# A change to a kernel

A Trainium2 kernel in raw Bass. Each change is traced through the code before it is run; then its result is given, and at the end why.

## The inputs

From the reference program:

~~~python
D_MODEL = 1024
BATCH = 1
SEQ = 2048
DEPTH = 1
DEC_BATCH = 8
DEC_SEQ = 4
PAST_LEN = 16384
PAGE_SIZE = 128
MIX_W = D_MODEL
MLSTM_W = MIX_W // 2
NH_M = 4
DV = MLSTM_W // NH_M
DK = DV // 2
CONV_CH = MIX_W - MLSTM_W
CONV_W = 3
D_FF = ((8 * D_MODEL + 3 * 256 - 1) // (3 * 256)) * 256
PLE_DIM = 256
CHUNK = 64
GATE_CAP = 15.0
EPS = 1e-6
PROJ_W = 2 * NH_M * DK + MLSTM_W + 2 * NH_M + MLSTM_W + 3 * CONV_CH
kernel_name = "hymba_mlstm_shortconv_decode_step"
_drawn_inputs = setup_inputs
def setup_inputs(seed: int = 0) -> dict:
    key = jax.random.key(seed)
    ks = jax.random.split(key, 24)
    nrm = jax.random.normal
    f32 = jnp.float32
    d = {}
    d["x_prompt"] = nrm(ks[0], (BATCH, SEQ, D_MODEL), f32)
    d["x_sample"] = nrm(ks[1], (DEC_BATCH, DEC_SEQ, D_MODEL), f32)
    d["p_prompt"] = nrm(ks[2], (DEPTH, BATCH, SEQ, PLE_DIM), f32)
    d["p_sample"] = nrm(ks[3], (DEPTH, DEC_BATCH, DEC_SEQ, PLE_DIM), f32)
    d["state_C"] = 0.5 * nrm(ks[4], (DEPTH, DEC_BATCH, NH_M, DK, DV), f32)
    d["state_n"] = 0.5 * nrm(ks[5], (DEPTH, DEC_BATCH, NH_M, DK), f32)
    d["state_m"] = 1.0 + 0.5 * nrm(ks[6], (DEPTH, DEC_BATCH, NH_M), f32)
    d["state_conv"] = nrm(ks[7], (DEPTH, DEC_BATCH, CONV_W - 1, CONV_CH), f32)
    d["g_mix"] = 1.0 + 0.02 * nrm(ks[8], (DEPTH, D_MODEL), f32)
    d["w_in"] = nrm(ks[9], (DEPTH, D_MODEL, PROJ_W), f32) * D_MODEL ** -0.5
    d["b_ig"] = 0.1 * nrm(ks[10], (DEPTH, NH_M), f32)
    d["b_fg"] = 3.0 + 0.1 * nrm(ks[11], (DEPTH, NH_M), f32)
    d["g_mh"] = 1.0 + 0.02 * nrm(ks[12], (DEPTH, MLSTM_W), f32)
    d["conv_w"] = nrm(ks[13], (DEPTH, CONV_W, CONV_CH), f32) * CONV_W ** -0.5
    d["w_out"] = nrm(ks[14], (DEPTH, MIX_W, D_MODEL), f32) * MIX_W ** -0.5
    d["g_ffn"] = 1.0 + 0.02 * nrm(ks[15], (DEPTH, D_MODEL), f32)
    d["w_gate"] = nrm(ks[16], (DEPTH, D_MODEL, D_FF), f32) * D_MODEL ** -0.5
    d["w_up"] = nrm(ks[17], (DEPTH, D_MODEL, D_FF), f32) * D_MODEL ** -0.5
    d["w_down"] = nrm(ks[18], (DEPTH, D_FF, D_MODEL), f32) * D_FF ** -0.5
    d["w_ple"] = nrm(ks[19], (DEPTH, PLE_DIM, D_MODEL), f32) * PLE_DIM ** -0.5
    d["g_ple"] = 1.0 + 0.02 * nrm(ks[20], (DEPTH, D_MODEL), f32)
    d["w_pg"] = nrm(ks[21], (DEPTH, D_MODEL, D_MODEL), f32) * D_MODEL ** -0.5
    d["g_final"] = 1.0 + 0.02 * nrm(ks[22], (D_MODEL,), f32)
    return d
def setup_inputs(seed=0):
    import zlib
    import numpy as np
    out = dict(_drawn_inputs(seed))
    spreads = {}
    factors = {'g_mh': 8.0, 'g_ffn': 5.001, 'g_ple': 7.965, 'g_final': 2.823}
    for name, (base, spread) in spreads.items():
        noise = np.random.default_rng([zlib.crc32(name.encode()), seed]).standard_normal(out[name].shape)
        drawn = base * np.exp(spread * noise) if base else spread * noise
        out[name] = __import__('jax').numpy.asarray(drawn.astype(out[name].dtype))
    for name, factor in factors.items():
        out[name] = (out[name] * factor).astype(out[name].dtype)
    return out
~~~

## The kernel

This version passes the check below. Parts that the changes do not touch are left out, as marked.

~~~python
from contextlib import ExitStack
import concourse.bass as bass
from concourse import mybir
ALU = mybir.AluOpType
ACT = mybir.ActivationFunctionType
F32 = mybir.dt.float32
F32R = mybir.dt.float32r
BF16 = mybir.dt.bfloat16
P = 128
D = 1024
KC = D // P
NH, DK, DV = 4, 64, 128
PAIRS = NH // 2
DFF = 2816
FFP = DFF // (2 * P)
PLE = 256
GATE_CAP = 15.0
EPS = 1e-6
NB_S, NT_S = 8, 4
TS = NB_S * NT_S
SEQ = 2048
TW = 704
NW_ = TW // 2
NTILE = 6
QSCALE = DK ** -0.5
NEG = -1e30
HI = 32
COL_G, COL_O = 2 * NH * DK + NH * DV, 2 * NH * DK + NH * DV + 2 * NH
COL_B = COL_O + NH * DV
COL_C = COL_B + 512
COL_H = COL_C + 512
RING = 5
CACHED = True
FOUR = True
AHEAD = 4
# ... lines 36 to 42 stand in the diff
IN_PAIRS = 12
IN_COLS = [0, 256, 512, 768, COL_C, COL_H, COL_O, COL_C + 256, COL_H + 256, COL_O + 256, COL_B, COL_B + 256]
IN_KINDS = ["q", "k", "v", "v", "C", "H", "o", "C", "H", "o", "B", "B"]
IN_HALF = [0, 0, 0, 0, 0, 0, 0, 1, 1, 1, 0, 1]
PRODUCTS = ("P1", "P6", "P5", "P7", "P2", "P4", "P3")
FOUR_PRODUCTS = ("P1", "P7", "P5", "P6", "P2", "P4", "P3")
FIRST_PRODUCTS = ("P1", "P5", "P2", "P6", "P7", "P4", "P3")
WEIGHT_OF = {"P1": "A11", "P2": "A12", "P3": "S4", "P4": "A22", "P5": "S1", "P6": "S2", "P7": "S3"}
OPERAND_OF = {"P1": 0, "P2": 1, "P3": 2, "P4": 3, "P5": 4, "P6": 5, "P7": 6}
SOURCES = {"in": (0, 4, 1, 2, 5, 6, 3), "out": (0, 4, 5, 6, 3), "ffn": (0, 4, 1, 2, 5, 6, 3), "pg": (4, 5, 6, 3)}
HIGHS = {"in": (0, 4, 1, 5, 6, 3, 2), "out": (0, 4, 1, 5, 6, 3, 2), "ffn": (0, 4, 1, 5, 6, 3, 2),
         "pg": (0, 4, 1, 5, 6, 3, 2)}
STAGES = ("in", "out", "ffn", "pg")
DUOS = [d for d, used in (((("out", 0), ("out", 1)), DUO_OUT), ((("gate", 0), ("up", 0)), DUO_FFN)) if used]
DUO_BANKS = {("out", 0): (0, 1, 2), ("out", 1): (3, 4, 5), ("gate", 0): (0, 1, 2), ("up", 0): (5, 3, 4)}
def in_duo(st, i):
    return any((st, i) in d for d in DUOS)
def counted(keys):
    return {k: i + 1 for i, k in enumerate(keys)}
class Super:
    def __init__(self, n):
        self.n = n
        self.sample = n == 2
        self.T = TW - TS if self.sample else TW
        self.N = self.T // 2
        self.TP = self.T - TS if self.sample else self.T
        self.row0 = TW * n
        self.tiles = [(t * P, min(P, self.T - t * P)) for t in range(NTILE)]
        self.nch = NTILE - 1 if self.sample else NTILE
        self.blocks = [slice(b * self.N, (b + 1) * self.N) for b in range(2)]
        self.events = {}
        base = 0
        if self.sample:
            self.events.update({1: ("scores", 5), 4: ("outputs", 5), 9: ("states", 0), 10: ("states", 1), 11: ("transposes", 5)})
            base = 11
        for c in range(self.nch):
            last = self.sample and c == self.nch - 1
            for kind, m in (("scores", 1), ("outputs", 4), ("transposes", 9 if last else 10)):
                self.events[base + 8 * c + m] = (kind, c)
        self.last_heads = 53 if self.sample else 52
        self.chunks = [c for m, (kind, c) in sorted(self.events.items()) if kind == "scores"]
    def event(self, m, kind):
        got = self.events.get(m)
        return got[1] if got and got[0] == kind else None
def down_before(p):
    return p // 2 if p % 2 and p < FFP - 1 else None
class Entry:
    def __init__(self, raw, src, total, first, prepared, kept, loaded):
        self.raw, self.src, self.total, self.first = raw, src, total, first
        self.prepared, self.kept, self.loaded = prepared, kept, loaded
        self.spare = None
def build(nc, x_prompt, x_sample, p_prompt, p_sample, state_C, state_n, state_m, state_conv, g_mix, w_in,
          b_ig, b_fg, g_mh, conv_w, w_out, g_ffn, w_gate, w_up, w_down, w_ple, g_ple, w_pg, g_final,
          y_prompt, y_sample, C_prompt, n_prompt, m_prompt, conv_prompt, C_sample, n_sample, m_sample,
          conv_sample):
    supers = [Super(0), Super(1), Super(2)]
    stored_x = [nc.dram_tensor(f"stored_x{n}", (P, KC, TW), F32, kind="Internal").ap() for n in range(3)]
    SLOT = TW * 4
    origin = (nc.sbuf_base + 31) // 32 * 32
    def at(name, shape, dt, offset):
        return nc.alloc_sbuf_tensor_at(name, shape, dt, offset=offset)
    wide = [at(f"wide{n}", [P, KC, TW], F32, origin + 8 * n * SLOT) for n in range(2)]
    xin = [at(f"xin{t}", [P, D], F32, origin + t * 4096) for t in range(NTILE)]
    qhi = at("qhi", [P, 7, 4, NW_], F32R, origin + 16 * SLOT)
    qlo = at("qlo", [P, 7, 4, NW_], F32R, origin + 30 * SLOT)
    qraw = at("qraw", [P, 7, 4, NW_], F32, origin + 30 * SLOT)
    R0 = origin + 44 * SLOT
    R = at("R", [P, KC, TW], F32, R0)
    hid = at("hid", [P, 2, 4, TW], F32R, R0)
    phi = at("phi", [P, 2, TW], F32R, R0)
    plo = at("plo", [P, 2, TW], F32R, R0 + 2 * SLOT)
    R23 = at("R23", [P, 4, NW_], F32, R0 + 2 * SLOT)
    R45 = at("R45", [P, 4, NW_], F32, R0 + 4 * SLOT)
    R67 = at("R67", [P, 4, NW_], F32, R0 + 6 * SLOT)
    G, LF, B, M, W, CS, EM, R1 = (R[:, n, :] for n in range(8))
    R1_high = at("R1_high", [P, TW], F32R, R0 + 2 * SLOT)
    R1_parts = at("R1_parts", [P, TW], F32R, R0 + 7 * SLOT)
    qw = R[:, 5:7, :]
    Cs = at("Cs", [P, PAIRS, NB_S, DV + 1], F32, R0)
    z0 = R0 + 8320
# ... lines 123 to 230 left out
    weight_parts = nc.dram_tensor("weight_parts", ((5 if KEEP_A11 else 4) * 42, P, 1024), F32, kind="Internal").ap()
# ... lines 232 to 256 left out
    def add_pairs(q, of, members, order, spares):
# ... lines 258 to 287 left out
        for j, n in enumerate(names):
            for m, (r, views, turn_) in enumerate(made):
                if n in views:
                    add_entry(r, views[n], turn_.get(n, 0), n == ("A11" if "A11" in views else "A12"))
                    if n in turn_ or KEEP_A11 and not stored and n == "A11":
                        keep_entry(of[m], n)
                else:
                    n_loads[0] += 1
                    entries.append(Entry(r, None, 0, False, None, None, kept_as[(of[m], n)]))
                    entries[-1].loads = n_loads[0]
# ... lines 298 to 303 left out
        add_pairs(q, [(st, i)], [(w, c0)], product_order(st, i), spares or {})
    def add_plain(src, ks, width, per, spares=None):
        r, buf = add_raw([(slice(0, ks * width), src)])
        v = buf[:, 0:ks * width].rearrange("p (k n) -> p k n", k=ks)
        for j, (k, n) in enumerate(per):
            add_entry(r, v[:, k, n], 0, j == 0)
            if spares and j in spares:
                add_spare(r, spares[j])
        end[r] = n_prepared[0]
    def banks_of(st, i):
        if in_duo(st, i):
            return DUO_BANKS[(st, i)]
        if st == "in":
            return (0, 1, 2, 6, 7) if i == 0 else (0, 1, 2, 6) if FOUR and i < 4 else (0, 1, 2)
        if st == "gate":
            return (0, 1, 2, 6, 7) if i == 0 else (0, 1, 2)
        if st == "up":
            return (3, 4, 5)
        if i == 0:
            return (0, 1, 2, 3, 4)
        return (0, 1, 2, 3) if FOUR else (3, 4, 5) if i % 2 else (0, 1, 2)
    def product_order(st, i):
        if in_duo(st, i):
            return FIRST_PRODUCTS
        return {5: FIRST_PRODUCTS, 4: FOUR_PRODUCTS, 3: PRODUCTS}[len(banks_of(st, i))]
    ALL4, ALL2 = slice(0, 4), slice(0, 2)
    def add_down(g, n=None):
        if g == 0:
            add_plain(w_down_v[:, 0:2, :], 2, D, [(ALL2, slice(256 * n, 256 * n + 256)) for n in range(4)])
            return
        for a in range(2):
            add_plain(w_down_v[:, 4 * g - 2:4 * g + 2, 512 * a:512 * a + 512], 4, 512,
                      [(ALL4, slice(P * j, P * j + P)) for j in range(4)], {1: n, 3: n + 1} if a and n is not None else None)
    for q in supers:
        for i in range(IN_PAIRS):
            add_pair(q.n, "in", i, w_in_v, IN_COLS[i])
            if i == 0:
                add_plain(w_in_v[:, :, COL_G:COL_G + P], 8, P, [(slice(0, 4), slice(0, P)), (slice(4, 8), slice(0, P))])
        if DUO_OUT:
            add_pairs(q.n, [("out", 0), ("out", 1)], [(w_out_v, 0), (w_out_v, 256)], FIRST_PRODUCTS, {})
        for i in range(2 if DUO_OUT else 0, 4):
            add_pair(q.n, "out", i, w_out_v, 256 * i)
        add_plain(w_ple_v[:, :, :], 2, D, [(ALL2, slice(256 * n, 256 * n + 256)) for n in range(4)])
        if DUO_FFN:
            add_pairs(q.n, [("gate", 0), ("up", 0)], [(w_gate_v, 0), (w_up_v, 0)], FIRST_PRODUCTS, {})
        for p in range(1 if DUO_FFN else 0, FFP):
            n = 4 * SPARE_PAIRS.index(p) if p in SPARE_PAIRS and not q.n else None
            add_pair(q.n, "gate", p, w_gate_v, 256 * p)
            if down_before(p) is not None:
                add_down(down_before(p), n)
            add_pair(q.n, "up", p, w_up_v, 256 * p, None if n is None else {0: n + 2, 2: n + 3})
        add_down(5)
        for i in range(4):
            add_pair(q.n, "pg", i, w_pg_v, 256 * i)
    RAWS = len(raws) // 3
    raw_end = [end[r] for r in range(len(raws))]
    entry_end = [0] * len(entries)
    written, drained = {}, {}
    operand_end = {}
    SOURCE = counted((q, st, i) for q in range(3) for st in STAGES for i in SOURCES[st])
    HIGH = counted((q, st, i) for q in range(3) for st in STAGES for i in HIGHS[st])
    LOW = counted((q, st, i) for q in range(3) for st in STAGES for i in HIGHS[st] if i != 2)
    LOW2 = counted((q, st) for q in range(3) for st in STAGES)
    STAGED = counted((q.n, c) for q in supers for c in q.chunks)
    SEQUENCE = [(st, i) for st, n in (("in", IN_PAIRS), ("out", 4)) for i in range(n)]
    SEQUENCE += [(w, p) for p in range(FFP) for w in ("gate", "up")] + [("pg", i) for i in range(4)]
    PAIR_NO = {(q, st, i): n + len(SEQUENCE) * q for q in range(3) for n, (st, i) in enumerate(SEQUENCE)}
    SILU = counted((q, p, x) for q in range(3) for p in range(FFP)
                   for x in (("11", "10", "01") if in_duo("gate", p) else ("1", "01")))
    HIDDEN = counted((q, p, c, b) for q in range(3) for p in range(FFP)
                     for c, b in (((1, None), (0, None)) if p < FFP - 1 else ((0, 0), (1, None), (0, 1))))
    PAIR_KEYS = [(q, st, i) for q in range(3) for st, i in SEQUENCE]
    BEFORE = {"in": "pg", "out": "in", "ffn": "out", "pg": "ffn"}
    def freed(q, st, i):
        if st == "in" and q == 0:
            return None
        return operand_end[(q - (st == "in"), BEFORE[st], i)]
    with ExitStack() as ctx:
        bank = [ctx.enter_context(nc.psum_tensor(f"bank{b}", [P, 512], F32)) for b in range(8)]
        def sem(name):
# ... lines 384 to 390 stand in the diff
        src_ready, high, low, low2 = sem("src_ready"), sem("high"), sem("low"), sem("low2")
        dve_own, pool_own, act_own = sem("dve_own"), sem("pool_own"), sem("act_own")
        x_in = [sem("x_in0"), sem("x_in1")]
        xin_in = [sem(f"xin_in{t}") for t in range(NTILE)]
        x_sq, x_root, x_stored = sem("x_sq"), sem("x_root"), sem("x_stored")
        rows_g, lf_abs, lf_soft, softcap, rows_made, rows_exp, parts_clear, parts_made = (
            sem(n) for n in ("rows_g", "lf_abs", "lf_soft", "softcap", "rows_made", "rows_exp", "parts_clear", "parts_made"))
        v_ready, staged_q, staged_qw = sem("v_ready"), sem("staged_q"), sem("staged_qw")
        sq_done, root_in, root_done, sigmoided = sem("sq_done"), sem("root_in"), sem("root_done"), sem("sigmoided")
        z_made, conv_made, gated, merged = sem("z_made"), sem("conv_made"), sem("gated"), sem("merged")
        states_in, batch_queries, batch_keys, states_made = (
            sem("states_in"), sem("batch_queries"), sem("batch_keys"), sem("states_made"))
        p_in, reload0, reload1, p_hi, p_lo = sem("p_in"), sem("reload0"), sem("reload1"), sem("p_hi"), sem("p_lo")
        x_out, res_sq, res_sum, res_mean, res_root = (sem(n) for n in ("x_out", "res_sq", "res_sum", "res_mean", "res_root"))
        e_sq, e_sum, e_mean, e_root, e_done = (sem(n) for n in ("e_sq", "e_sum", "e_mean", "e_root", "e_done"))
        silu_done, h_raw, h_hi, h_lo, x3 = (sem(n) for n in ("silu_done", "h_raw", "h_hi", "h_lo", "x3"))
        sig_done, x4 = sem("sig_done"), sem("x4")
        gain_in, y_sq, y_root, y_made = sem("gain_in"), sem("y_sq"), sem("y_root"), sem("y_made")
        y_out = [sem(f"y_out{p}") for p in range(3)]
        small_out, cs_out = sem("small_out"), sem("cs_out")
        rows_in, rows_split, rows_joined = sem("rows_in"), sem("rows_split"), sem("rows_joined")
        spare_in, spare_sums = sem("spare_in"), sem("spare_sums")
        ctx.enter_context(nc.allow_non_contiguous_dma(reason="gains, biases and small states"))
        block = ctx.enter_context(nc.Block())
        N_SMALL = 7
        def y_tile_no(q, t):
            return NTILE * q + t
        def last_read_of(q, i):
            return drained[(q, "in", i, "P2")], drained[(q, "in", i, "P3")]
        @block.tensor
        def _(pe):
            n_free, n_full, n_prod, n_entry = [0] * 8, [0] * 8, [0], [0]
            pe.wait_ge(consts_made, 1)
            def take(b):
                if n_free[b]:
                    pe.wait_ge(free[b], n_free[b])
                n_free[b] += 1
                return free[b], n_free[b]
            def filled(key, b, last):
                n_full[b] += 1
                last.then_inc(full[b], 1)
                written[key], drained[key] = (full[b], n_full[b]), (free[b], n_free[b])
            def multiplied(key, b, last):
                n_prod[0] += 1
                last.then_inc(prod, 1)
                written[key], drained[key] = (prod, n_prod[0]), (free[b], n_free[b])
            def skip_spares():
                while n_entry[0] < len(entries) and entries[n_entry[0]].spare is not None:
                    n_entry[0] += 1
            def entry_ready(e):
                w = entries[e]
# ... lines 442 to 448 stand in the diff
                else:
                    pe.wait_ge(low, LOW[(q.n, st, i)])
            def three(o, hi, lo, mh, ml, begins, ends):
                nc.tensor.matmul(o, hi, mh, start=begins, stop=False, skip_group_check=True)
                nc.tensor.matmul(o, hi, ml, start=False, stop=False, skip_group_check=True)
                return nc.tensor.matmul(o, lo, mh, start=False, stop=ends, skip_group_check=True)
            def product(q, st, i, name):
                banks = banks_of(st, i)
                a, b, c = banks[0:3]
                home = {"P1": a, "P2": a, "P5": b, "P3": b, "P6": c, "P7": c, "P4": c}
                begins = ["P1", "P5", "P6"]
                if in_duo(st, i):
                    home.update(P4=a)
                    begins += ["P4"]
                elif len(banks) > 3:
                    home.update(P7=banks[3], P4=banks[-1])
                    begins += ["P7", "P4"]
                stage = st if st in STAGES else "ffn"
                e, bk, op = n_entry[0], home[name], OPERAND_OF[name]
                hi = whi[e % RING][:, :].rearrange("p (k n) -> p k n", k=4)
                lo = wlo[e % RING][:, :].rearrange("p (k n) -> p k n", k=4)
                entry_ready(e)
                if (stage, i) in (("in", 0), ("out", 0), ("pg", 0)) or st == "gate" and i == 0:
                    operand_ready(q, stage, op)
                take(bk)
                o = bank[bk][:, 0:q.N]
                for k in range(4):
                    last = three(o, hi[:, k, :], lo[:, k, :], qhi[:, op, k, 0:q.N], qlo[:, op, k, 0:q.N],
                                 name in begins and k == 0, k == 3)
                multiplied((q.n, st, i, name), bk, last)
                operand_end[(q.n, stage, op)] = n_prod[0]
                entry_end[e] = n_prod[0]
                n_entry[0] += 1
                skip_spares()
            def pair(q, st, i, after, base):
                for j, name in enumerate(product_order(st, i)):
                    product(q, st, i, name)
                    after(base + j)
            def duo(q, one, two, after):
                for j, name in enumerate(FIRST_PRODUCTS):
                    product(q, *one, name)
                    after(2 * j)
                    product(q, *two, name)
                    after(2 * j + 1)
            def gates(q):
                e = n_entry[0]
                for n in range(2):
                    entry_ready(e + n)
                hi = [whi[(e + n) % RING][:, :].rearrange("p (k n) -> p k n", k=4) for n in range(2)]
                lo = [wlo[(e + n) % RING][:, :].rearrange("p (k n) -> p k n", k=4) for n in range(2)]
                for b, terms in enumerate((((0, 0), (1, 1)), ((0, 0), (0, 4), (1, 2)))):
                    bk = 6 + b
                    take(bk)
                    for m, (n, op) in enumerate(terms):
                        for k in range(4):
                            last = three(bank[bk][:, 0:q.N], hi[n][:, k, :], lo[n][:, k, :], qhi[:, op, k, 0:q.N],
                                         qlo[:, op, k, 0:q.N], m == 0 and k == 0, m == len(terms) - 1 and k == 3)
                    multiplied((q.n, "gates", b), bk, last)
                entry_end[e] = entry_end[e + 1] = n_prod[0]
                n_entry[0] += 2
            def plain(key, e, ks, n, bk, mh, ml, need=None):
                entry_ready(e)
                take(bk)
                width = 512 // ks
                hi = whi[e % RING][:, :].rearrange("p (k n) -> p k n", k=ks)
                lo = wlo[e % RING][:, :].rearrange("p (k n) -> p k n", k=ks)
                N = mh[0].shape[-1]
                for k in range(ks):
                    cols_ = slice(n * P, (n + 1) * P)
                    if need is not None and k == 2:
                        pe.wait_ge(h_hi, HIDDEN[need])
                        pe.wait_ge(h_lo, HIDDEN[need])
                    last = three(bank[bk][:, 0:N], hi[:, k, cols_], lo[:, k, cols_], mh[k], ml[k], k == 0, k == ks - 1)
                multiplied(key, bk, last)
                entry_end[e] = n_prod[0]
            def to_features(q, t, src, banks):
                t0, n = q.tiles[t]
                for m, bk in enumerate(banks):
                    take(bk)
                    for c in range(4):
# ... lines 529 to 825 left out
        def _(sp):
# ... lines 827 to 837 left out
            def keep_parts(which, names=None):
                for e, w in enumerate(entries):
                    if w.raw in which and w.kept and (names is None or names(w)):
                        sp.wait_ge(lo_done, w.prepared)
                        sp.dma_start(weight_parts[w.kept - 1], wring[e % RING][:, :].bitcast(F32))\
                            .then_inc(parts_kept[w.kept % 6], 16)
# ... lines 844 to 920 left out
                sp.dma_start(pst[:, 0:5, :], p_prompt[0, 0, q.row0:q.row0 + 5 * P, :].rearrange("(t p) n -> p t n", p=P))\
                    .then_inc(p_in, 16)
                n = q.tiles[5][1]
                last = p_sample[0].rearrange("b s n -> (b s) n") if q.sample else p_prompt[0, 0, q.row0 + 5 * P:q.row0 + q.T, :]
                sp.dma_start(pst[0:n, 5, :], last).then_inc(p_in, 16)
            q = supers[0]
            for t in range(NTILE):
                sp.dma_start(xin[t][0:q.tiles[t][1], :], x_source(q, t)).then_inc(xin_in[t], 16)
                if t == 2:
                    raw()
                    sp.dma_start(gmix[:, :], g_mix[0].rearrange("(c p) -> p c", p=P)).then_inc(gmix_in, 16)
            raw()
            constants()
            for q in supers:
                for r in range(RAWS):
                    if (q.n, r) not in ((0, 0), (0, 1)):
                        raw()
                    if q.n:
                        if r == 2:
                            gains(q.n)
                        if 3 <= r <= 6:
                            y_tiles(supers[q.n - 1], ((0,), (1, 2), (3, 4), (5,))[r - 3])
                    if q.sample and r == 4:
                        state_rows_in()
                    if q.sample and r == 6:
                        sample_states_in()
                    if q.sample and r == 8:
                        sample_states_out()
                    if r == 13:
                        sp.wait_ge(*written[("K", q.n, q.chunks[-1])])
                        sp.dma_start(q.X[:, 0:4, 0:q.T], stored_x[q.n][:, 0:4, 0:q.T]).then_inc(reload0, 16)
                    if r == 14:
                        embeddings_in(q)
                        sp.wait_ge(src_ready, SOURCE[(q.n, "out", 4)])
                        sp.dma_start(q.X[:, 4:8, 0:q.T], stored_x[q.n][:, 4:8, 0:q.T]).then_inc(reload1, 16)
                    if q.sample and 20 <= r < 20 + N_SMALL:
                        small_output(r - 20)
                    if SPARE and q.n == 0 and r in (24, 30, 36, 42):
                        spare_weights((r - 24) // 6)
                    if q.n < 2 and r in (51, 53):
                        next_tiles(supers[q.n + 1], (0, 1) if r == 51 else (4, 5))
                    now = q.n * RAWS + r
                    pairs_ = {b: (a, b) for a, b in duo_raws}
                    if now in pairs_:
                        keep_parts(pairs_[now], lambda w: w.prepared < raw_end[pairs_[now][0]])
                    elif now - 1 in pairs_:
                        keep_parts(pairs_[now - 1], lambda w: w.prepared >= raw_end[pairs_[now - 1][0]])
                    if now and now not in pairs_ and now - 1 not in pairs_:
                        keep_parts((now - 1,))
                    if q.n < 2 and r == 52:
                        next_tiles(supers[q.n + 1], (2, 3))
            gains(3)
            q = supers[2]
            for t in range(NTILE):
                sp.wait_ge(*drained[("y", 2, t, 1)])
                sp.dma_start(y_target(q, t), y_end[t % 3][0:q.tiles[t][1], :]).then_inc(y_out[t % 3], 16)
            for p in range(3):
                sp.wait_ge(y_out[p], 16 * (2 + (6 if p < 2 else 0)))
            sp.wait_ge(small_out, 16 * N_SMALL)
            sp.wait_ge(cs_out, 16 * PAIRS)
        @block.scalar
        def _(act):
            n_hi, n_own = [0], [0]
            act.wait_ge(consts_made, 1)
            def link(ins):
                n_own[0] += 1
                ins.then_inc(act_own, 1)
                act.wait_ge(act_own, n_own[0])
            def one_ahead():
                e = n_hi[0]
                n_hi[0] += 1
                if e >= len(entries):
                    return
                w = entries[e]
                if e >= RING:
                    if entries[e - RING].spare is None:
                        act.wait_ge(prod, entry_end[e - RING])
                    before = entries[e - RING].kept
                    if before:
                        act.wait_ge(parts_kept[before % 6], 16 * ((before + 5) // 6))
# ... lines 1001 to 1007 stand in the diff
                if w.total:
                    act.wait_ge(sums if w.spare is None else spare_sums, w.total)
                k = w.src.shape[1]
                nc.scalar.activation(whi[e % RING][:, :].rearrange("p (k n) -> p k n", k=k), w.src, ACT.Copy).then_inc(hi_done, 1)
            def ahead():
                one_ahead()
                if n_hi[0] < len(entries) and entries[n_hi[0]].spare is not None:
                    one_ahead()
            def high_of(q, st, i):
                if i in SOURCES[st]:
                    act.wait_ge(src_ready, SOURCE[(q.n, st, i)])
                elif st == "out":
                    act.wait_ge(gated, 6 * q.n + (5 if i == 1 else 6))
                else:
                    act.wait_ge(x3, 16 * q.n + (7, 15, 16)[i])
                if freed(q.n, st, i):
                    act.wait_ge(prod, freed(q.n, st, i))
                nc.scalar.activation(qhi[:, i, :, 0:q.N], source(q, st, i), ACT.Copy).then_inc(high, 1)
            def product(q, st, i, name, corner, func=ACT.Copy):
                n, a = PAIR_NO[(q.n, st, i)], banks_of(st, i)[0]
                ahead()
                if name == "P1":
                    act.wait_ge(*written[(q.n, st, i, "P1")])
                    if n >= 2:
                        act.wait_ge(*drained[PAIR_KEYS[n - 2] + ("P3",)])
                    nc.scalar.activation(t1[n % 2][:, 0:q.N], bank[a][:, 0:q.N], ACT.Copy).then_inc(free[a], 1)
                if name == "P2" and corner is not None:
                    act.wait_ge(*written[(q.n, st, i, "P2")])
                    nc.scalar.activation(corner, bank[a][:, 0:q.N], func).then_inc(free[a], 1)
            def pair(q, st, i, corner, after, base, func=ACT.Copy):
                for j, name in enumerate(product_order(st, i)):
                    product(q, st, i, name, corner, func)
                    after(base + j)
            def duo(q, one, two, corner, after, func=ACT.Copy):
                for j, name in enumerate(FIRST_PRODUCTS):
                    product(q, *one, name, corner, func)
                    after(2 * j)
                    product(q, *two, name, None)
                    after(2 * j + 1)
            def x_squares(q, t, src):
                n = q.tiles[t][1]
                for m in range(2):
                    link(nc.scalar.activation(junk[0:n, :], src[0:n, m * 512:(m + 1) * 512], ACT.Square, scale=D ** -0.5,
                                              accum_out=x_sums[0:n, m, t:t + 1]))
                act.sem_inc(x_sq, 1)
            def next_squares(q, t):
                act.wait_ge(x_in[t % 2], 16 * (3 * (q.n - 1) + t // 2 + 1))
                x_squares(q, t, xs[t % 2])
            def x_evict(q, t, bk, m):
                t0, n = q.tiles[t]
                act.wait_ge(*written[("x", q.n, t, m)])
                nc.scalar.activation(R[:, 4 * m:4 * m + 4, t0:t0 + n], bank[bk][:, 0:4 * n].rearrange("p (c t) -> p c t", c=4),
                                     ACT.Copy).then_inc(free[bk], 1)
            def x_store(q, t):
                t0, n = q.tiles[t]
                act.wait_ge(*drained[("x", q.n, t, 0)])
                act.wait_ge(*drained[("x", q.n, t, 1)])
                act.dma_start(stored_x[q.n][:, :, t0:t0 + n], R[:, :, t0:t0 + n]).then_inc(x_stored, 16)
            def y_squares(q, t, banks):
                n, no = q.tiles[t][1], y_tile_no(q.n, t)
                act.wait_ge(*written[("y", q.n, t, 1)])
                if no >= 3:
                    act.wait_ge(y_root, no - 2)
                for m, bk in enumerate(banks):
                    link(nc.scalar.activation(junk[0:n, :], bank[bk][0:n, :], ACT.Square, scale=D ** -0.5,
                                              accum_out=y_sums[0:n, no % 3, m:m + 1]))
                act.sem_inc(y_sq, 1)
            def gate_soft(q):
                T = q.T
                act.wait_ge(low2, LOW2[(q.n, "in")])
                for b in range(2):
                    act.wait_ge(*written[("lf", q.n, b)])
                    nc.scalar.activation(EM[0:NH, q.blocks[b]], bank[5 + 2 * b][0:NH, 0:q.N], ACT.Abs).then_inc(lf_abs, 1)
                nc.scalar.activation(G[0:NH, 0:T], G[0:NH, 0:T], ACT.Tanh, scale=1.0 / GATE_CAP).then_inc(softcap, 1)
                act.wait_ge(lf_abs, 3 * q.n + 2)
                nc.scalar.activation(EM[0:NH, 0:T], EM[0:NH, 0:T], ACT.Exp, scale=-1.0).then_inc(lf_abs, 1)
                act.wait_ge(lf_abs, 3 * q.n + 3)
                nc.scalar.activation(EM[0:NH, 0:T], EM[0:NH, 0:T], ACT.Ln, bias=1.0).then_inc(lf_soft, 1)
            def gate_exps(q):
                act.wait_ge(rows_made, q.n + 1)
# ... lines 1088 to 2392 left out
~~~

## The check

Each version is built for the chip and then run in the instruction-level simulator with its race detector on. The run must end, and the outputs must be finite and agree with the reference within bounds. A version can fail by a data race, a semaphore race, a deadlock, NaN or inf, wrong values, a read of memory that it has not written, or a refusal by the build. The simulator fills memory that was never written with NaN and refuses most reads of bytes that still belong to an earlier tile. The race detector takes semaphore waits and drains, with what follows from them, as order. Queue order serves between TensorE's matmuls and transposes, except in the row-tile case below; on another engine it does not order a compute instruction's write after an earlier compute instruction's read, whatever the distance. It also counts as data races, when nothing orders them, two engines on one PSUM bank and 32-partition quadrant, reads included; two matmuls from different row tiles of one tiling mode into one bank and quadrant; and two Pool instructions in which different Q7 cores both read or both write the same 16 partitions, the cores being counted from each operand's start partition. A wait on an engine's compute instruction covers its earlier compute instructions. Most reads of SBUF or PSUM bytes last written under another tensor's name are refused, padding included.

## Change 1, to the kernel above

~~~diff
--- before.py
+++ after.py
@@ -36,7 +36,7 @@
 DUO_OUT = True
 DUO_FFN = True
 SPARE = True
-KEEP_A11 = False
+KEEP_A11 = True
 SPARE_PAIRS = (3, 5, 7, 9) if SPARE else ()
 SPARE_SUMS = ("S1", "S3", "S2", "S4")
 N_CONSTS = 2 + 3 + 3 + 1
@@ -384,7 +384,7 @@
             return ctx.enter_context(nc.semaphore(name))
         gmix_in, consts_in, consts_made = sem("gmix_in"), sem("consts_in"), sem("consts_made")
         landed = [sem("landed_even"), sem("landed_odd")]
-        parts_kept, parts_loaded = [sem(f"parts_kept{j}") for j in range(6)], [sem(f"parts_loaded{j}") for j in range(4)]
+        parts_kept, parts_loaded = [sem(f"parts_kept{j}") for j in range(6)], [sem(f"parts_loaded{j}") for j in range(6)]
         sums, hi_done, lo_done, prod = sem("sums"), sem("hi_done"), sem("lo_done"), sem("prod")
         full = [sem(f"full{b}") for b in range(8)]
         free = [sem(f"free{b}") for b in range(8)]
@@ -442,7 +442,7 @@
                 if w.prepared:
                     pe.wait_ge(lo_done, w.prepared)
                 else:
-                    pe.wait_ge(parts_loaded[w.loads % 4], 16 * ((w.loads + 3) // 4))
+                    pe.wait_ge(parts_loaded[w.loads % 6], 16 * ((w.loads + 5) // 6))
             def operand_ready(q, st, i):
                 if i == 2:
                     pe.wait_ge(low2, LOW2[(q.n, st)])
@@ -1001,7 +1001,7 @@
                 if w.loaded:
                     act.wait_ge(parts_kept[w.loaded % 6], 16 * ((w.loaded + 5) // 6))
                     act.dma_start(wring[e % RING][:, :].bitcast(F32), weight_parts[w.loaded - 1])\
-                        .then_inc(parts_loaded[w.loads % 4], 16)
+                        .then_inc(parts_loaded[w.loads % 6], 16)
                     return
                 if w.first:
                     act.wait_ge(landed[w.raw % 2], raw_landed[w.raw])
~~~

### Trace

1. Hunks in order.
   - `KEEP_A11 = True` widens `weight_parts` from 4*42 to 5*42 rows and enables the A11 branch of `keep_entry`. It also makes A11 a loaded entry in the later passes.
   - The `parts_loaded` list goes from 4 to 6 semaphores.
   - PE's wait in `entry_ready` uses `% 6` and `(loads + 5) // 6`.
   - ACT's load increments `parts_loaded[w.loads % 6]`.

2. Do the counts agree? `n_loads[0]` is raised before it is stored, so loads start at 1. Load 1 uses semaphore 1, value 16. Load 5 uses semaphore 5, value 16. Load 6 uses semaphore 0, and (6+5)//6 = 1 gives 16. Load 7 uses semaphore 1, value 32. Load 12 uses semaphore 0, value 32. Increment and wait match on every trip.

3. Can two loads in flight share one semaphore? The Trainium skill's DMA page warns that a shared semaphore can be filled by the later DMA's early engine completions. With A11 loaded, the order `P1, P6, P5, P7, P2, P4, P3` gives S4 of one pair followed by A11, S2, S1, S3 of the next, five loads in a row. Load n at entry e is issued after `act.wait_ge(prod, entry_end[e - RING])`, so entry e-5 has been multiplied. Load n-6 lies at e-6 or earlier, and PE passed its `parts_loaded` wait before multiplying it. Its 16 therefore arrived in full, and six semaphores cover a ring of five.

4. Size of the DRAM tensor. The products use A11, A12, A22 and S1 to S4. Per pass there are 12 + 4 + 22 + 4 = 42 pairs, so 5*42 = 210 rows hold four sums and A11. The expression carries the flag, and kept numbers index `weight_parts[w.kept - 1]`. The numbering inside `keep_entry` is left out.

5. Is a kept A11 slot read safely? In pass 0, ACT writes whi and lo follows; SP waits `lo_done` for `w.prepared` before copying `wring`. Before slot e is refilled, ACT waits for `parts_kept` of entry e-5. Kept k and k-6 lie at least six entries apart. Refilling slot e-6 at entry e-1 already waited for that earlier copy, so six kept semaphores still suffice. The extra kept entry per pair does not alter this distance bound.

6. Reading back. `w.loaded` makes ACT wait for `parts_kept[w.loaded % 6]` at `(w.loaded + 5) // 6`, so the DRAM row has landed. The old slot's readers are closed by `prod`. For the remaining raw views, the first flag moves: `n == ("A11" if "A11" in views else "A12")`. A12 is then the first raw-fed product in all three orders, ahead of A22, so the landed wait precedes both.

7. Does the earlier kept entry make a cycle? A plain pair previously first kept its second entry, which held back e0+6. A11 now holds back e0+5. SP copies raw r at `now = r + 1`, after `raw()`. For a duo (13, 14) the copy comes at now 14, with the first-half filter; A11 of both members is prepared before `raw_end` of the first. Entry e0+5 now needs A11 of the first member, where e0+7 needed S1 before.

8. What can SP meet before such a copy? At r = 13 it waits for `written[("K", ...)]`, and at r = 14 for `src_ready` of ("out", 4). If AHEAD = 4 entries are primed, ACT reaches e0+5 in product 1 rather than product 2 of a plain pair, and product 1 rather than 3 of the duo. A stall can arise if those SP waits need ACT work placed later than that. In pair 11 the last transposes event, m = 50, falls at product 1 if m counts from pair 4. The site that writes K and the ACT calls for out are left out, so neither a cycle nor its absence is shown.

9. Other boundaries. SP calls `keep_parts` for the final pg raw at pass 1, r = 0, after `raw()`. Spares occur only in pass 0 while loads occur only in passes 1 and 2, so `skip_spares` does not disturb the load distance. Two more semaphores keep the printed set at about 120. SBUF shapes do not grow.

10. Weighing. No printed line gives a race or a wrong value. The riskiest new access is ACT's load of A11 into `wring`, closed by the `prod`, `parts_kept` and `parts_loaded` waits. The residual risk is a hang at SP's copies around r = 13 or 14, which no printed line establishes. A pass is the likelier result.

Verdict before the run: it passes the check (chance of passing: 69 in 100).

### Result

The version passed the check. It also gave the right result on a Trainium2 chip.

## Why change 1 passed

A near version failed with a semaphore race:

~~~text
SemaphoreRace: Activation (I-21610) increments semaphore 113:parts_loaded2 from 112 to 128 and is not ordered after PE (I-6582)'s wait for it >= 112, which can be met by Activation (I-21580) (incremented it to 112) and also by this update: on hardware the wait may pass after either.
~~~

From that version to this one:

~~~diff
--- before.py
+++ after.py
@@ -385,5 +385,5 @@
         gmix_in, consts_in, consts_made = sem("gmix_in"), sem("consts_in"), sem("consts_made")
         landed = [sem("landed_even"), sem("landed_odd")]
-        parts_kept, parts_loaded = [sem(f"parts_kept{j}") for j in range(6)], [sem(f"parts_loaded{j}") for j in range(4)]
+        parts_kept, parts_loaded = [sem(f"parts_kept{j}") for j in range(6)], [sem(f"parts_loaded{j}") for j in range(6)]
         sums, hi_done, lo_done, prod = sem("sums"), sem("hi_done"), sem("lo_done"), sem("prod")
         full = [sem(f"full{b}") for b in range(8)]
@@ -443,5 +443,5 @@
                     pe.wait_ge(lo_done, w.prepared)
                 else:
-                    pe.wait_ge(parts_loaded[w.loads % 4], 16 * ((w.loads + 3) // 4))
+                    pe.wait_ge(parts_loaded[w.loads % 6], 16 * ((w.loads + 5) // 6))
             def operand_ready(q, st, i):
                 if i == 2:
@@ -1002,5 +1002,5 @@
                     act.wait_ge(parts_kept[w.loaded % 6], 16 * ((w.loaded + 5) // 6))
                     act.dma_start(wring[e % RING][:, :].bitcast(F32), weight_parts[w.loaded - 1])\
-                        .then_inc(parts_loaded[w.loads % 4], 16)
+                        .then_inc(parts_loaded[w.loads % 6], 16)
                     return
                 if w.first:
~~~

The easiest place to break is the reuse of a `parts_loaded` semaphore. With A11 loaded, S4 (P3) of one pair is followed by A11 and three sums of the next: five loads in consecutive entries. Before filling entry e, ACT waits on PE's progress only for `entry_end[e - RING]`, with RING = 5. So PE is known to have passed its wait for entry e-5, not for e-4.

With `% 4`, load n shares a semaphore with load n-4, which can sit at e-4. The message shows this. `parts_loaded2` at 112 is load 26 and at 128 is load 30, so PE's wait for load 26 could be met by either. The numbers likely mean S4 of in pair 1 and S2 of in pair 2 (both in the order of `FOUR_PRODUCTS`), four entries apart, if 16 loads precede pass 1. The two gate entries would widen the gap between pairs 0 and 1.

With `% 6`, load n-6 is at e-6 or earlier, so the `prod` wait orders it. The rule comes from the message. The Trainium skill's DMA page gives the hardware form: two DMAs in flight on one semaphore can satisfy a wait early.

In the kernel before the change, four loads per seven entries kept n-4 at least five entries back.

The trace in hindsight. The forecast was right. Step 3 decided it: five loads in a row, a ring of five, n-6 at e-6 or earlier.

Step 9 is likely false in "loads occur only in passes 1 and 2". The message's loads 26 and 30 do not fit five loads per pair counted from 1 at the start of pass 1: they would be P1 and P3 of pair 5, six entries apart. They fit if the four pg pairs load 16 sums in pass 0. The deciding lines are left out, and the distance argument survives. Also in step 9, "about 120" semaphores recounts to 114.

Steps 4, 7 and 8 leaned on left-out lines. The run settles the doubt about a hang at SP's copies.

To carry over. When more ring entries become DMA loads, find the densest run of loads and check that the previous load on the same semaphore is at least as many entries back as the producer's wait on the consumer reaches, or that the new load is otherwise ordered after that load's increments.
